# A change to a kernel

A Trainium2 kernel in raw Bass for eight cores. Each change is traced through the code before it is run; then its result is given, and at the end why.

## The inputs

From the reference program:

~~~python
D_MODEL = 2048
BATCH = 8
SEQ = 2048
DEPTH = 1
HEAD_DIM = 64
MIX_WIDTH = D_MODEL
DIFF_WIDTH = MIX_WIDTH // 2
DIFF_HEADS = DIFF_WIDTH // (2 * HEAD_DIM)
SWA_WIDTH = MIX_WIDTH - DIFF_WIDTH
SWA_Q_HEADS = SWA_WIDTH // HEAD_DIM
SWA_KV_HEADS = SWA_Q_HEADS // 4
SWA_GROUP = SWA_Q_HEADS // SWA_KV_HEADS
WINDOW = 128
Q_BLOCK = 128
D_FF = -(-8 * D_MODEL // (3 * 256)) * 256
RMS_EPS = 1e-5
DIFF_Q_COLS = DIFF_HEADS * 2 * HEAD_DIM
DIFF_K_COLS = DIFF_HEADS * 2 * HEAD_DIM
DIFF_V_COLS = DIFF_HEADS * 2 * HEAD_DIM
SWA_Q_COLS = SWA_Q_HEADS * HEAD_DIM
SWA_K_COLS = SWA_KV_HEADS * HEAD_DIM
SWA_V_COLS = SWA_KV_HEADS * HEAD_DIM
IN_COLS = DIFF_Q_COLS + DIFF_K_COLS + DIFF_V_COLS + SWA_Q_COLS + SWA_K_COLS + SWA_V_COLS
def setup_inputs(seed: int = 0) -> dict:
    key = jax.random.key(seed)
    ks = jax.random.split(key, 16)
    f32 = jnp.float32
    nrm = lambda k, shape, s: jax.random.normal(k, shape, f32) * s
    return {
        "x": nrm(ks[0], (BATCH, SEQ, D_MODEL), 1.0),
        "attn_norm_w": 1.0 + nrm(ks[1], (DEPTH, D_MODEL), 0.02),
        "w_in": nrm(ks[2], (DEPTH, D_MODEL, IN_COLS), D_MODEL ** -0.5),
        "lambda_q1": nrm(ks[3], (DEPTH, HEAD_DIM), 0.1),
        "lambda_k1": nrm(ks[4], (DEPTH, HEAD_DIM), 0.1),
        "lambda_q2": nrm(ks[5], (DEPTH, HEAD_DIM), 0.1),
        "lambda_k2": nrm(ks[6], (DEPTH, HEAD_DIM), 0.1),
        "subln_w": 1.0 + nrm(ks[7], (DEPTH, 2 * HEAD_DIM), 0.02),
        "sinks": nrm(ks[8], (DEPTH, SWA_Q_HEADS), 0.5),
        "w_out": nrm(ks[9], (DEPTH, MIX_WIDTH, D_MODEL), MIX_WIDTH ** -0.5),
        "ffn_norm_w": 1.0 + nrm(ks[10], (DEPTH, D_MODEL), 0.02),
        "w_gate": nrm(ks[11], (DEPTH, D_MODEL, D_FF), D_MODEL ** -0.5),
        "w_up": nrm(ks[12], (DEPTH, D_MODEL, D_FF), D_MODEL ** -0.5),
        "w_down": nrm(ks[13], (DEPTH, D_FF, D_MODEL), D_FF ** -0.5),
        "final_norm_w": 1.0 + nrm(ks[14], (D_MODEL,), 0.02),
    }
~~~

## The kernel

This version passes the check below. Parts that the changes do not touch are left out, as marked.

~~~python
import math
from dataclasses import dataclass, field
import numpy as np
import concourse.bass as bass
import concourse.mybir as mybir
from concourse.bass_utils import run_bass_kernel_spmd
F32 = mybir.dt.float32
BF16 = mybir.dt.bfloat16
AF = mybir.ActivationFunctionType
ALU = mybir.AluOpType
AX = mybir.AxisListType
S = 2048
D = 2048
NK = 16
GT = 512
EPS = 1e-5
LAMBDA_INIT = 0.8 - 0.6 * math.exp(-0.3 * 0)
SLOPE_D = [2.0 ** (-8.0 * (h + 1) / 8) for h in range(8)]
SLOPE_S = [2.0 ** (-8.0 * (h + 1) / 16) for h in range(16)]
NSLOT = 5
NOBF = 3
LAG = 2
THIRDS = [(0, 15), (15, 30), (30, 44)]
SPANS = [(t, 0, GT) for _ in range(2) for t in range(4)] + [(0, 0, GT), (1, 0, GT), (2, 0, GT), (3, 0, 256), (3, 256, GT)]
NSPAN = len(SPANS)
UNITS = ([("d", h) for h in range(7, 1, -1)] + [("w", c, i) for c in range(2) for i in range(4)]
         + [("d", 1), ("d", 0)])
KBUF = [0, 1, 0, 1, 0, 1] + [0] * 4 + [1] * 4 + [0, 1]
VBUF = [0, 0, 1, 1, 0, 0] + [1] * 8 + [0, 0]
VSET = {4: 2, 6: 4, 14: 3}
def heads_of(u):
    return [u[1], u[1]] if u[0] == "d" else [8 * u[1] + u[2], 8 * u[1] + 4 + u[2]]
def chunk_of(u):
    return u[1] if u[0] == "d" else 8 + 4 * u[1] + u[2]
def qk_columns():
    cols = [np.arange(128) + h * 128 for h in range(8)]
    cols += [np.arange(128) + 1024 + h * 128 for h in range(8)]
    for c in range(2):
        for i in range(4):
            a, b = 8 * c + i, 8 * c + 4 + i
            cols.append(np.concatenate([np.arange(64) + 3072 + a * 64, np.arange(64) + 3072 + b * 64]))
    cols += [np.arange(128) + 4096 + c * 128 for c in range(2)]
    return cols
def v_columns():
    cols = [np.concatenate([np.arange(128) + 2048 + h * 128 for h in (a, a - 1)]) for a in (7, 5, 3, 1)]
    return cols + [np.arange(256) + 4352]
def out_rows():
    rows = [np.arange(1024)]
    for c in range(2):
        for i in range(4):
            for hd in (8 * c + i, 8 * c + 4 + i):
                rows.append(1024 + hd * 64 + np.arange(64))
    return np.concatenate(rows)
# ... lines 54 to 77 left out
BIAS_G = [(h, dd) for h in range(7, 1, -1) for dd in range(-3, 13)]
BIAS_D = [(0, h, d) for h in (1, 0) for d in range(5)] + [(1, h, d) for h in range(16) for d in range(2)]
BIAS_AT = {("g",) + b: n for n, b in enumerate(BIAS_G)}
BIAS_AT.update({b: len(BIAS_G) + n for n, b in enumerate(BIAS_D)})
NBIAS = len(BIAS_AT)
def far(h, d):
    return d > 0 and SLOPE_D[h] * (128 * (d - 1) + 1) > 124.0
def items_of(u, g, job):
    T0 = 4 * g
    out = []
# ... lines 88 to 118 left out
class Plan:
# ... lines 120 to 123 left out
        self.jobs = []
# ... lines 125 to 135 left out
    def step(self, *s):
        self.steps.append(s)
    def bank(self):
        b = self.banks[self.turn % len(self.banks)]
        self.turn += 1
        return b
    def piece(self, *p):
        self.pieces.append(p)
        self.piece_last.append(-1)
        r = len(self.pieces) - 1
        slot = r if r <= NSLOT else (r - 1) % NSLOT
        self.slot.append(slot)
        self.slot_turn.append(self.slot[:r].count(slot) + 1)
        return r
    def follower(self, r):
        return None if r == NSLOT else r + NSLOT + (1 if r < NSLOT else 0)
    def begin(self, grp):
        n = len(self.groups)
        self.groups.append(grp)
        grp.bank = self.bank()
        grp.first = any(self.piece_last[r] < 0 for r in grp.pieces)
        kind = {"o": "x2", "d": "x2"}.get(grp.kind, grp.kind)
        self.empty[kind] += 1
        grp.seq = self.empty[kind]
        for r in grp.pieces:
            self.piece_last[r] = n
        return n
    def projections(self, units):
# ... lines 164 to 177 left out
        return out
    def whole(self, grp, empty=True):
        n = self.begin(grp)
        self.step("mm", n, 0, grp.count)
        if empty:
            self.step("ev", n)
        self.release(n)
        return n
    def release(self, n):
        for r in self.groups[n].pieces:
            if r in self.final and self.final[r] == id(self.groups[n]):
                if self.follower(r) is not None:
                    self.step("ld", self.follower(r))
    def stretch(self, groups):
        assert not self.rest
        self.rest = groups
        for grp in groups:
            for r in grp.pieces:
                self.final[r] = id(grp)
    def fill(self, cost):
        self.owed += cost
        while self.rest and self.owed >= 0.5:
            grp = self.rest[0]
            if self.done == 0:
                self.current = self.begin(grp)
                self.turned = 0
            k = min(grp.count - self.done, max(1, int(self.owed / grp.cost + 0.5)))
            ripe = [t for t in self.transposes if t[0] > 0]
            if ripe and self.turned < 2:
                at = grp.count * (2 + self.turned) // 4
                if self.done < at:
                    k = min(k, at - self.done)
                else:
                    self.transposes.remove(ripe[0])
                    self.step("tr", ripe[0][1], self.other_bank(grp.bank))
                    self.turned += 1
            self.step("mm", self.current, self.done, self.done + k)
            self.owed -= k * grp.cost
            self.done += k
            if self.done == grp.count:
                self.rest.pop(0)
                self.done = 0
                self.step("ev", self.current)
                self.release(self.current)
                self.after_group()
    def other_bank(self, b):
        return self.bank() if len(self.banks) > 2 else 1 - b
    def all_transposes(self):
        for t in self.transposes:
            self.step("tr", t[1], self.bank())
        self.transposes = []
    def after_group(self):
        for f in self.hooks:
            f()
    def flush(self):
        self.fill(1e6)
        self.owed = 0.0
    def run_jobs(self, jobs, reserve):
        lists = []
        for (n, g) in jobs:
            j = len(self.jobs)
            its = items_of(UNITS[n], g, j)
            first = len(self.items) + sum(len(x) for x in lists)
            lists.append(its)
            self.jobs.append((n, g, first, first + len(its) - 1))
        total = sum(len(x) for x in lists)
        work = sum((grp.count - (self.done if i == 0 else 0)) * grp.cost for i, grp in enumerate(self.rest))
        each = max(0.0, work - reserve * len(jobs)) / total
        boundary = min(reserve, work / len(jobs))
        for its in lists:
            for it in its:
                self.items.append(it)
                i = len(self.items) - 1
                self.step("qk", i)
                if i >= 1 and self.items[i - 1].masks:
                    self.step("mk", i - 1)
                self.fill(each / 2)
# ... lines 255 to 259 left out
    def pv(self, i, boundary):
        if self.items[i].first:
            self.fill(boundary)
        self.step("pv", i)
        if self.items[i].last:
            j = self.items[i].job
            self.step("f1", j)
            self.half_done.append(j)
            self.due.append([1, j])
    def rest_of_output(self):
        while self.half_done:
            self.step("f1b", self.half_done.pop(0))
    def later(self):
        for t in self.transposes:
            t[0] += 1
        for d in list(self.due):
            d[0] -= 1
            if d[0] < 0:
                self.due.remove(d)
                assert len(self.transposes) < NOBF
                self.step("f2", d[1])
                self.transposes.append([0, d[1]])
    def drain(self, last_masks=True):
        n = len(self.items)
        if self.items[n - 1].masks:
            self.step("mk", n - 1)
        for i in range(n - LAG, n):
            self.fill(3)
            self.later()
            self.pv(i, 6)
            self.fill(3)
            self.rest_of_output()
        for _ in range(3):
            self.fill(3)
            self.later()
    def build(self):
# ... lines 296 to 301 left out
        self.banks, self.turn = [0, 1], 0
        nu = len(UNITS)
        for s in range(nu - 2):
            self.stretch(self.projections([s + 1]))
            self.run_jobs([(s, g) for g in range(4)], 12 if UNITS[s][0] == "d" else 6)
            self.flush()
        p = self.projections([nu - 1])
# ... lines 309 to 315 left out
        self.flush()
        self.step("xa")
        self.outproj_a(nu)
        self.outproj_b()
        self.ffn(0)
        self.ffn(1)
    def opening(self):
        q, k = self.piece("wi", UNITS[0][1]), self.piece("wi", 8 + UNITS[0][1])
        v = [[self.piece("wv", a, half) for half in range(2)] for a in range(2)]
        for r in range(NSLOT + 1):
            self.step("ld", r)
        waiting = []
        for tg in range(4):
            gq, gk = Dense("q", UNITS[0][1], tg, [q]), Dense("k", 8 + UNITS[0][1], tg, [k])
            gv = [Dense("v", a, 2 * tg + i, v[a], 2 * a, count=32, cost=0.5) for a in range(2) for i in range(2)]
            if tg == 3:
                for grp in (gq, gk, gv[1], gv[3]):
                    for r in grp.pieces:
                        self.final[r] = id(grp)
            self.step("x", tg, 0)
            for n in waiting[:2]:
                self.step("ev", n)
            self.step("x", tg, 1)
            for n in waiting[2:]:
                self.step("ev", n)
            if tg == 0:
                waiting = [self.begin(gq), self.begin(gk)]
                for i in range(NK):
                    for n in waiting:
                        self.step("mm", n, i, i + 1)
                self.step("S", tg, self.bank())
                waiting.append(self.whole(gv[0], False))
                self.step("B", tg, self.bank())
                waiting += [self.whole(x, False) for x in gv[1:]]
            else:
                self.step("S", tg, self.bank())
                waiting = [self.whole(gq, False)]
                self.step("B", tg, self.bank())
                waiting += [self.whole(x, False) for x in [gk] + gv]
        for n in waiting:
            self.step("ev", n)
    def outproj_a(self, nu):
        while self.due:
            self.later()
        groups = []
        for d in range(NK):
            r = self.piece("wo", d)
            groups += [Dense("o", d, tg, [r], sid=4 + tg) for tg in range(2)]
        for grp in groups:
            for r in grp.pieces:
                self.final[r] = id(grp)
        self.hooks = [self.square_last]
        self.sums = []
        self.rest = groups[:12]
        self.all_transposes()
        self.run_jobs([(nu - 1, 3)], 12)
        self.drain()
        self.flush()
        self.banks = list(range(8))
        self.rest = groups[12:]
        for _ in range(3):
            self.fill(8)
            self.later()
        self.flush()
        self.step("xb")
        self.sums_out()
        self.hooks = []
        assert not self.transposes and not self.due
    def square_last(self):
        grp = self.groups[-1]
        self.step("sq", grp.sid, grp.a)
        self.sums_out()
        if grp.a:
            self.sums.append((grp.sid, grp.a))
    def sums_out(self):
        while self.sums:
            self.step("ac", *self.sums.pop(0))
    def outproj_b(self):
        groups = []
        for d in range(NK):
            r = self.piece("wo", d)
            groups += [Dense("o", d, tg, [r], sid=4 + tg) for tg in (2, 3)]
        self.stretch(groups)
        h2 = [(tg, k) for tg in (0, 1) for k in range(NK)]
        for n in range(32):
            self.fill(16)
            self.square_last()
            if n in (1, 2):
                self.step("S", 4 + n - 1, self.bank())
            if n in (3, 4):
                self.step("B", 4 + n - 3, self.bank())
            for _ in range(2):
                if n >= 4 and h2 and (h2[0][0] == 0 or n >= 5):
                    self.step("h2", *h2.pop(0))
            if n >= 3:
# ... lines 411 to 413 left out
    def ffn(self, half):
        tgs = (2 * half, 2 * half + 1)
        n = 0
        h2 = [(tg, k) for k in range(NK) for tg in (2, 3)] if half == 0 else []
        fo = [(8 + tg, d) for d in range(NK) for tg in (0, 1)] if half == 1 else []
        sid = 6 if half == 0 else 8
        for j in range(3):
# ... lines 421 to 423 left out
        for t, (f0, f1) in enumerate(THIRDS):
            for f in range(f0, f1):
                for kind in ("g", "u"):
# ... lines 427 to 430 left out
                    for grp in pair:
                        self.whole(grp)
                        count += 1
                        if count in (2, 3):
                            self.step("S", sid + count - 2, self.bank())
                        if count in (5, 6):
                            self.step("B", sid + count - 5, self.bank())
                        if count > 6 and h2:
                            self.step("h2", *h2.pop(0))
                            if len(h2) >= 3:
                                self.step("rl", 32 - len(h2) + 2)
                        if count > 6 and fo:
                            self.step("fo", *fo.pop(0))
                            if len(fo) % 2 == 0:
                                self.step("xr", 15 - len(fo) // 2)
                if half == 1 and t == 2 and f % 2:
                    self.step("lw", (f - f0) // 2)
            self.sums = []
            if half == 1 and t == 2:
                self.last_third()
                break
            for d in range(NK):
                r = self.piece("wd", d, t)
                pair = [Dense("d", d, tg, [r], count=f1 - f0, k0=t, sid=8 + tg) for tg in tgs]
                self.final[r] = id(pair[1])
                for grp in pair:
                    self.whole(grp)
                    if t == 2:
                        self.square_last()
            self.sums_out()
    def last_third(self):
        for d in range(7, NK):
            self.step("lw", d)
        fo = []
        for sid in range(10, NSPAN):
            tg, c0, c1 = SPANS[sid]
            for d in range(NK):
                self.whole(Dense("d", d, tg, [], count=14, k0=2, cols=(c0, c1), sid=sid))
                self.square_last()
                if sid > 10 and d == 1:
                    self.step("S", sid - 1, self.bank())
                if sid > 10 and d == 3:
                    self.step("B", sid - 1, self.bank())
                    fo += [(sid - 1, x) for x in range(NK)]
                if fo:
                    self.step("fo", *fo.pop(0))
                if fo and sid == 12:
                    self.step("fo", *fo.pop(0))
            self.sums_out()
        for f in fo:
            self.step("fo", *f)
        self.step("S", NSPAN - 1, self.bank())
        self.step("B", NSPAN - 1, self.bank())
        for d in range(NK):
            self.step("fo", NSPAN - 1, d)
def build_nc():
    nc = bass.Bass("TRN2", target_bir_lowering=False)
    PE, ACT, DVE, POOL, SP = nc.tensor, nc.scalar, nc.vector, nc.gpsimd, nc.sync
    plan = Plan()
    steps, groups, items, jobs, pieces = plan.steps, plan.groups, plan.items, plan.jobs, plan.pieces
    def din(name, shape):
        return nc.dram_tensor(name, shape, F32, kind="ExternalInput").ap()
# ... lines 493 to 500 left out
    out = nc.dram_tensor("out", [D, S], F32, kind="ExternalOutput").ap()
    x2s = nc.dram_tensor("x2s", [32, 128, GT], F32, kind="Internal").ap()
# ... lines 503 to 509 left out
    def at(name, shape, dt, offset):
        return nc.alloc_sbuf_tensor_at(name, shape, dt, offset=offset)
    hT = at("hT", [128, NK, S], BF16, at_a)
    X2 = at("X2", [128, NK, 1024], F32, at_a)
    stage = [at(f"stage{i}", [128, NK, GT], F32, at_b + i * 32768) for i in range(2)]
    OB = at("OB", [128, NK, S], BF16, at_b)
# ... lines 516 to 528 left out
    XS = at("XS", [128, 8, GT], F32, at_c + 16384)
    RS = at("RS", [128, 3, GT], F32, at_c + 39424)
# ... lines 531 to 534 left out
    def const(name, shape, dt):
        n = 2 if dt == BF16 else 4
        for q in shape[1:]:
            n *= q
        t = at(name, shape, dt, place["at"])
        place["at"] += (n + 31) // 32 * 32
        return t
# ... lines 542 to 568 left out
    ps = nc.alloc_psum_tensor("ps", [128, 8, GT], F32)
    def sem(name):
        return nc.alloc_semaphore(name)
    s_set_pool, s_set_dve, s_set_act = sem("s_set_pool"), sem("s_set_dve"), sem("s_set_act")
    s_par = sem("s_par")
    s_x = [[sem(f"s_x{i}{q}") for q in range(4)] for i in range(2)]
    s_w = [sem(f"s_w{i}") for i in range(NSLOT + 1)]
# ... lines 576 to 583 left out
    s_qk = sem("s_qk")
# ... lines 585 to 589 left out
    s_vev = sem("s_vev")
    s_exp = sem("s_exp")
    s_oT = sem("s_oT")
    s_sil = sem("s_sil")
# ... lines 594 to 598 left out
    s_dch = sem("s_dch")
    s_fr = sem("s_fr")
    s_vq = sem("s_vq")
    s_obf = sem("s_obf")
# ... lines 603 to 608 left out
    s_von = sem("s_von")
    exp_end, mk_end, diff_seq = [], [], {}
    ne = nm = 0
    for it in items:
        e = []
        for m in range(2):
            ne += len(it.exps)
            e.append(ne)
        exp_end.append(e)
        nm += 1 if it.masks else 0
        mk_end.append(nm)
    for j, (n, g, a, b) in enumerate(jobs):
        if UNITS[n][0] == "d":
            diff_seq[j] = len(diff_seq) + 1
    ac_done = [15, 30, 45, 60, 90, 90, 120, 120, 150, 150, 165, 180, 195]
    n_sum = {"q": s_qke, "k": s_qke, "v": s_vev, "o": s_x2, "d": s_x2, "g": s_sil, "u": s_glu}
    seq = {"q": 0, "v": 0, "o": 0, "g": 0, "u": 0}
    qk_ready, v_ready, x2_at = {}, {}, {}
    for s in steps:
        if s[0] == "ev":
# ... lines 629 to 632 left out
            if kind == "q":
                qk_ready[grp.kind, grp.a, grp.tg] = grp.seq
            if grp.kind == "o" or grp.kind == "d" and grp.k0 == 2:
                x2_at[grp.sid, grp.a] = grp.seq
            if kind == "v":
                v_ready[grp.a, grp.tg] = grp.seq
    last_of = {}
    for i, it in enumerate(items):
        for (kt, q, col) in it.blocks:
            last_of[it.job, q] = i
    def q_row(u):
        return u[1] if u[0] == "d" else 16 + 4 * u[1] + u[2]
    def k_row(u):
        return 8 + u[1] if u[0] == "d" else 24 + u[1]
    def v_set(u):
        return (7 - u[1]) // 2 if u[0] == "d" else 4
    def v_block(n, kt, m):
        u = UNITS[n]
        if u[0] == "d":
            return Vd[VBUF[n]][:, kt, 1 - u[1] % 2, :]
        return Vs[:, kt, 2 * u[1] + m, :]
    def pv_place(n, m, q):
        if UNITS[n][0] == "w":
            return 5 + m, q * 66
        return (5 + m, q * 130) if q < 3 else (7, m * 130)
    def tile_of(tg, d, c0=0, c1=GT):
        return X2[:, d, tg % 2 * GT + c0:tg % 2 * GT + c1]
    def acc_of(sid):
        tg, c0, c1 = SPANS[sid]
        return acc_in[tg % 2][:] if sid < 4 else rbc[:, 2 + tg % 2, c0:c1]
    def rbc_of(sid):
        tg, c0, c1 = SPANS[sid]
        return rbc[:, tg if sid < 4 else tg % 2, c0:c1]
    def kept(d, f):
        return OB[:, d % 8 * 2 + f // 7, d // 8 * 1024 + f % 7 * 128:d // 8 * 1024 + (f % 7 + 1) * 128]
    def score_bank(i, m):
        return 2 + (2 * i + m) % 3
    def slot(r):
        s = plan.slot[r]
        return wr[:, s, :] if s < NSLOT else wx[:]
    def pe_program():
        freed = [None] * 8
        st = {"tr": 0, "x2": 0, "glu": 0, "third": -1}
        def take(b, sem_, value):
            if freed[b] is not None:
                PE.wait_ge(*freed[b])
            freed[b] = (sem_, value)
        def inputs(n, grp, i):
            if grp.kind == "q" and grp.unit == 0:
                PE.wait_ge(s_hT, grp.tg * 16 + i + 1)
            if grp.kind == "o" and i == 0 and grp.a == 0 and grp.tg % 2 == 0:
                PE.wait_ge(s_oT, st["tr"])
            if grp.kind == "g" and i == 0 and grp.a == 0:
                PE.wait_ge(s_h2, 16 * (grp.tg + 1) if grp.tg < 2 else 64)
            if grp.kind == "d" and i == 0 and st["third"] != (grp.tg // 2, grp.k0):
                PE.wait_ge(s_glu, st["glu"] - 2)
            if grp.kind == "d" and i == grp.count - 1 and st["third"] != (grp.tg // 2, grp.k0):
                PE.wait_ge(s_glu, st["glu"])
                st["third"] = (grp.tg // 2, grp.k0)
        def dense(n, a, b):
            grp = groups[n]
            if a == 0:
                take(grp.bank, n_sum[grp.kind], grp.seq)
                if not grp.pieces and grp.sid == 10:
                    PE.wait_ge(s_wl[grp.a], 32)
                if grp.first:
                    for r in grp.pieces:
                        PE.wait_ge(s_w[plan.slot[r]], 16 * plan.slot_turn[r])
            for i in range(a, b):
                inputs(n, grp, i)
                w = slot(grp.pieces[i // 8 % 2 if grp.kind == "v" else 0]) if grp.pieces else None
                if grp.kind == "v":
                    j, k = i // 16, i % 16
                    t = (2 * grp.tg + j) * 128
                    ins = PE.matmul(out=ps[:, grp.bank, j * 256:(j + 1) * 256], lhsT=hT[:, k, t:t + 128],
                                    rhs=w[:, k % 8 * 256:(k % 8 + 1) * 256], start=(i == 0), stop=(k == 15),
                                    skip_group_check=True)
                else:
                    rhs = {"q": hT, "k": hT, "d": act}.get(grp.kind, OB)
                    c = (grp.tg % 2 if grp.kind == "d" else grp.tg) * GT
                    c0, c1 = grp.cols
                    ins = PE.matmul(out=ps[:, grp.bank, c0:c1],
                                    lhsT=w[:, i * 128:(i + 1) * 128] if grp.pieces else kept(grp.a, i),
                                    rhs=rhs[:, i, c + c0:c + c1], start=(i == 0), stop=(i == grp.count - 1))
                if i == grp.count - 1:
                    ins.then_inc(s_dg, 1)
            if grp.kind == "u" and b == grp.count:
                st["glu"] += 1
        def scores(i):
            it = items[i]
            n, g, first, last = jobs[it.job]
            u = UNITS[n]
            if it.first:
                PE.wait_ge(s_qke, max(qk_ready["q", q_row(u), g], qk_ready["k", k_row(u), g]))
            for m in range(2):
                take(score_bank(i, m), s_exp, exp_end[i][m])
            for x, (kt, q0, nq, col) in enumerate(it.mms):
                for m in range(2):
                    r = slice(m * 64, (m + 1) * 64)
                    c = (4 * g + q0) * 128
                    ins = PE.matmul(out=ps[:, score_bank(i, m), col:col + nq * 128],
                                    lhsT=Kb[KBUF[n]][r, kt * 128:(kt + 1) * 128],
                                    rhs=Qb[n % 2][r, c:c + nq * 128], start=True, stop=True)
                    if x == len(it.mms) - 1:
                        ins.then_inc(s_qk, 1)
        def values(i):
            it = items[i]
            n, g, first, last = jobs[it.job]
            u = UNITS[n]
            if it.first:
                for b in ((5, 6, 7) if u[0] == "d" else (5, 6)):
                    take(b, s_fr, it.job + 1)
                PE.wait_ge(s_vev, v_ready[v_set(u), 2 * g + 1])
                st["opened"] = set()
                if u[0] == "w":
                    PE.wait_ge(s_von, 3)
            if it.masks:
                PE.wait_ge(s_msk, mk_end[i])
            else:
                PE.wait_ge(s_exp, exp_end[i][1])
            for x, (kt, q, col) in enumerate(it.blocks):
                for m in range(2):
                    b, c = pv_place(n, m, q)
                    v = v_block(n, kt, m)
                    w = 130 if u[0] == "d" else 66
                    ins = PE.matmul(out=ps[:, b, c:c + w], lhsT=pT[:, i % 3, m, col:col + 128], rhs=v,
                                    start=b not in st["opened"], stop=last_of[it.job, q] == i, skip_group_check=True)
                    st["opened"].add(b)
            ins.then_inc(s_pv, 1)
        def transposes(j, b):
            n = jobs[j][0]
            st["tr"] += 1
            take(b, s_oT, st["tr"])
            if UNITS[n][0] == "d":
                PE.wait_ge(s_obf, diff_seq[j])
            else:
                PE.wait_ge(s_fr, j + 1)
            tp = ps[:, b, 0:256].bitcast(BF16)
            for q in range(4):
                ins = PE.transpose(out=tp[:, q * 128:(q + 1) * 128], in_=obf[:, j % NOBF, q, :], identity=ident[:])
            ins.then_inc(s_tr, 1)
        def sums(sid, b):
            acc = acc_of(sid)
            n = (SPANS[sid][2] - SPANS[sid][1]) // 128
            take(b, s_v, sid + 1)
            PE.wait_ge(s_ac, ac_done[sid])
            for j in range(n):
                ins = PE.matmul(out=ps[:, b, j:j + 1], lhsT=acc[:, j * 128:(j + 1) * 128], rhs=ones[:, 0:1],
                                start=(j == 0), stop=True, skip_group_check=True)
            ins.then_inc(s_S, 1)
        def spread(sid, b):
            take(b, s_rb, sid + 1)
            PE.wait_ge(s_rs, sid + 1)
            for j in range((SPANS[sid][2] - SPANS[sid][1]) // 128):
                ins = PE.matmul(out=ps[:, b, j * 128:(j + 1) * 128],
                                lhsT=rst[:, sid, j:j + 1].broadcast_to([128, 128]), rhs=identf[:],
                                start=(j == 0), stop=True, skip_group_check=True)
            ins.then_inc(s_B, 1)
        PE.wait_ge(s_set_pool, 12)
        PE.wait_ge(s_von, 2)
        for s in steps:
            if s[0] == "mm":
                dense(*s[1:])
            elif s[0] == "qk":
                scores(s[1])
            elif s[0] == "pv":
                values(s[1])
            elif s[0] == "tr":
                transposes(*s[1:])
            elif s[0] == "S":
                sums(*s[1:])
            elif s[0] == "B":
                spread(*s[1:])
    def act_program():
        st = {"e": 0, "ring": 0, "tr": 0}
        def exps(i):
            it = items[i]
            if i == 0:
                ACT.wait_ge(s_ac, 60)
            if i >= 3:
                ACT.wait_ge(s_pv, i - 2)
            for m in range(2):
                ACT.wait_ge(s_qk, 2 * i + m + 1)
                for (col, nc_, b) in it.exps:
                    ACT.activation(out=pT[:, i % 3, m, col:col + nc_], in_=ps[:, score_bank(i, m), col:col + nc_],
                                   func=AF.Exp, scale=0.125, bias=bias[:, b[m]:b[m] + 1]).then_inc(s_exp, 1)
        def square(sid, k, src):
            if k == 0:
                if sid >= 2:
                    ACT.wait_ge(s_S, min(sid - 1, 10))
                dst = acc_of(sid)
            else:
# ... lines 825 to 831 left out
        def empty(n):
            grp = groups[n]
            if grp.kind == "v":
                ACT.wait_ge(s_dg, n + 1)
                if grp.a < 2:
                    ACT.wait_ge(s_rs, grp.tg // 2 + 1)
                for j in range(2):
                    t = 2 * grp.tg + j
                    src = ps[:, grp.bank, j * 256:(j + 1) * 256]
                    if grp.a < 4:
                        dst, src = Vd[VBUF[grp.unit]][:, t, :, 0:128], src.rearrange("p (h e) -> p h e", h=2)
                    else:
                        dst, src = Vs[:, t, :, 0:64], src.rearrange("p (h e) -> p h e", h=4)
                    ins = ACT.activation(out=dst, in_=src, func=AF.Copy, scale=rst[:, t // 4, t % 4:t % 4 + 1])
                ins.then_inc(s_vev, 1)
            elif grp.kind == "g":
                ACT.wait_ge(s_dg, n + 1)
                if grp.seq > 2:
                    ACT.wait_ge(s_glu, grp.seq - 2)
                ACT.activation(out=sg[:, (grp.seq - 1) % 2, :], in_=ps[:, grp.bank, :],
                               func=AF.Silu).then_inc(s_sil, 1)
        def output(j, b):
            n, g, first, last = jobs[j]
            st["tr"] += 1
            ACT.wait_ge(s_tr, st["tr"])
            ACT.activation(out=OB[:, chunk_of(UNITS[n]), g * GT:(g + 1) * GT], in_=ps[:, b, 0:256].bitcast(BF16),
                           func=AF.Copy).then_inc(s_oT, 1)
        def constants():
            ACT.wait_ge(s_set_dve, 4)
            ACT.activation(out=lsm[:, 2:4], in_=lsm[:, 0:2], func=AF.Exp).then_inc(s_set_act, 1)
            ACT.wait_ge(s_set_pool, 12)
            for h in range(16):
                ACT.activation(out=sinkp[:, h:h + 1], in_=Td[:, 0:1], func=AF.Exp, scale=SLOPE_S[h],
                               bias=sinkbc[:, h:h + 1]).then_inc(s_set_act, 1)
        for s in steps:
            if s[0] == "x":
                for k in range(8 * s[2], 8 * s[2] + 8):
                    if k % 4 == 0:
                        ACT.wait_ge(s_x[s[1] % 2][k // 4], 16 * (s[1] // 2 + 1))
                    square(s[1], k, stage[s[1] % 2][:, k, :])
                if s[1:] == (0, 1):
# ... lines 873 to 890 left out
                    ACT.wait_ge(s_h2, 32)
                elif sid in (8, 9):
                    ACT.wait_ge(s_h2, 64)
                elif sid >= 10:
                    ACT.wait_ge(s_fo, 32)
                ACT.activation(out=rbc_of(sid), in_=ps[:, b, 0:SPANS[sid][2] - SPANS[sid][1]],
                               func=AF.Copy).then_inc(s_rb, 1)
    def dve_program():
        st = {"sq": 0, "ac": 0, "dch": 0, "h2": 0, "x2": {}}
        sq_at = {}
        def chained(ins):
            ins.then_inc(s_dch, 1)
            st["dch"] += 1
        def add_square(sid, k):
            DVE.wait_ge(s_sq, sq_at[sid, k])
            if st["ac"]:
                DVE.wait_ge(s_ac, st["ac"])
            r = st["ac"]
            acc = acc_of(sid)
            src = sq_in[:, r % 3, :] if sid < 4 else sqr[:, r % 2, SPANS[sid][1]:SPANS[sid][2]]
            st["ac"] += 1
            DVE.tensor_tensor(out=acc, in0=acc, in1=src, op=ALU.add).then_inc(s_ac, 1)
        def prepare(tg, half):
            for k in range(8 * half, 8 * half + 8):
                if k % 4 == 0:
                    DVE.wait_ge(s_x[tg % 2][k // 4], 16 * (tg // 2 + 1))
                DVE.tensor_scalar(out=hT[:, k, tg * GT:(tg + 1) * GT], in0=stage[tg % 2][:, k, :],
                                  scalar1=nw[:, 0, k:k + 1], scalar2=None, op0=ALU.mult).then_inc(s_hT, 1)
                st["sq"] += 1
                sq_at[tg, k] = st["sq"]
                if k >= 2:
                    add_square(tg, k - 1)
            if half:
                add_square(tg, NK - 1)
        def empty(n):
            grp = groups[n]
            if grp.kind in ("v", "g"):
                return
            src = ps[:, grp.bank, grp.cols[0]:grp.cols[1]]
            if grp.kind in ("q", "k"):
                if grp.unit == 0:
                    DVE.wait_ge(s_rb, grp.tg + 1)
                DVE.wait_ge(s_dg, n + 1)
                dst = Qb[grp.unit % 2] if grp.kind == "q" else Kb[KBUF[grp.unit]]
                DVE.tensor_tensor(out=dst[:, grp.tg * GT:(grp.tg + 1) * GT], in0=src, in1=rbc[:, grp.tg, :],
                                  op=ALU.mult).then_inc(s_qke, 1)
            elif grp.kind == "u":
                if grp.seq == 1:
                    for i in range(8):
                        DVE.wait_ge(s_xt[i], 64)
                DVE.wait_ge(s_sil, grp.seq)
                DVE.wait_ge(s_dg, n + 1)
                f = grp.a - THIRDS[grp.a // 15][0]
                DVE.tensor_tensor(out=act[:, f, grp.tg % 2 * GT:(grp.tg % 2 + 1) * GT],
                                  in0=sg[:, (grp.seq - 1) % 2, :], in1=src, op=ALU.mult).then_inc(s_glu, 1)
            else:
                if grp.kind == "o" and grp.tg >= 2:
                    j = 2 * grp.a + grp.tg - 2
                    DVE.wait_ge(s_xl[j % 8], 16 * (j // 8 + 1))
                    dst = XS[:, j % 8, :]
                else:
                    dst = tile_of(grp.tg, grp.a, *grp.cols)
                    before = st["x2"].get((grp.tg, grp.a))
                    if before:
                        DVE.wait_ge(s_x2, before)
                    else:
                        DVE.wait_ge(s_xa[grp.a], 16 if grp.tg < 2 else 32)
                    st["x2"][grp.tg, grp.a] = grp.seq
                DVE.wait_ge(s_dg, n + 1)
                DVE.tensor_tensor(out=dst, in0=src, in1=dst, op=ALU.add).then_inc(s_x2, 1)
        def mask(i):
            it = items[i]
            DVE.wait_ge(s_exp, exp_end[i][1])
            for x, (col, nb, which) in enumerate(it.masks):
                tile = (maskC if which == "C" else maskP)[:]
                for m in range(2 if nb > 1 else 1):
# ... lines 967 to 975 left out
        def diff_output(j, last):
# ... lines 977 to 990 left out
            for q in range(4):
                src = o6[:, q, 0:128] if q < 3 else o7[:, 1, 0:128]
                ins = DVE.scalar_tensor_tensor(out=ost[:, q, :], in0=src, scalar=rn[:, q:q + 1], in1=ost[:, q, :],
                                               op0=ALU.mult, op1=ALU.add)
            ins.then_inc(s_fr, 1)
        def head_squares(j):
            DVE.wait_ge(s_fr, j + 1)
            chained(DVE.tensor_tensor(out=sqo[:], in0=ost[:], in1=ost[:], op=ALU.mult))
            DVE.wait_ge(s_dch, st["dch"])
            chained(DVE.tensor_reduce(out=ssq[:], in_=sqo[:], axis=AX.X, op=ALU.add))
            DVE.wait_ge(s_dch, st["dch"])
            DVE.tensor_scalar(out=vq[:], in0=ssq[:], scalar1=1.0 / 128, scalar2=EPS, op0=ALU.mult,
                              op1=ALU.add).then_inc(s_vq, 1)
        def window_output(j, u, last):
# ... lines 1005 to 1014 left out
            for m in range(2):
                ins = DVE.tensor_tensor(out=obf[:, j % NOBF, :, m * 64:(m + 1) * 64], in0=o[m][:, :, 0:64],
                                        in1=rden[:, m, :].unsqueeze(2).broadcast_to([128, 4, 64]), op=ALU.mult)
            ins.then_inc(s_fr, 1)
        def normalised(j):
            DVE.wait_ge(s_rq, diff_seq[j])
            if j >= NOBF:
                DVE.wait_ge(s_tr, j - 2)
            for q in range(4):
                ins = DVE.scalar_tensor_tensor(out=obf[:, j % NOBF, q, :], in0=ost[:, q, :], scalar=rq[:, q:q + 1],
                                               in1=sublnbc, op0=ALU.mult, op1=ALU.mult)
            ins.then_inc(s_obf, 1)
# ... lines 1027 to 1040 left out
        def final(sid, d):
            tg, c0, c1 = SPANS[sid]
            if d == 0:
                DVE.wait_ge(s_rb, sid + 1)
            DVE.wait_ge(s_x2, x2_at[sid, d])
            dst = tile_of(tg, d, c0, c1)
            DVE.scalar_tensor_tensor(out=dst, in0=dst, scalar=nw[:, 2, d:d + 1], in1=rbc_of(sid),
                                     op0=ALU.mult, op1=ALU.mult).then_inc(s_fo, 1)
# ... lines 1049 to 1078 left out
        for s in steps:
# ... lines 1080 to 1093 left out
            elif s[0] == "f1":
                n, g, first, last = jobs[s[1]]
                if UNITS[n][0] == "d":
                    diff_output(s[1], last)
                else:
                    window_output(s[1], UNITS[n], last)
            elif s[0] == "f1b":
                if s[1] in diff_seq:
# ... lines 1102 to 1108 left out
            elif s[0] == "ac":
                add_square(*s[1:])
            elif s[0] == "h2":
                ffn_input(*s[1:])
            elif s[0] == "fo":
                final(*s[1:])
    def pool_program():
        st = {"set": 0}
        def made(ins):
            ins.then_inc(s_set_pool, 1)
            st["set"] += 1
        def selected(tile, op, fill, base_, pattern, cm):
            POOL.wait_ge(s_set_pool, st["set"])
            made(POOL.affine_select(out=tile[:], in_=tile[:], compare_op=op, fill=fill, base=base_, pattern=pattern,
                                    channel_multiplier=cm))
        def source(name, a, *more):
            if name == "wi":
                return wi[a], 2048
            if name == "wv":
                return wv[a, more[0]], 2048
            if name == "wd":
                f0, f1 = THIRDS[more[0]]
                return wd[a][:, f0 * 128:f1 * 128], (f1 - f0) * 128
            return {"wo": wo, "wg": wg, "wu": wu}[name][a], 2048
        def load(r):
            if r >= len(pieces):
                return
            if r > NSLOT:
                POOL.wait_ge(s_dg, plan.piece_last[before[r]] + 1)
            src, n = source(*pieces[r])
            POOL.dma_start(out=slot(r)[:, 0:n], in_=src).then_inc(s_w[plan.slot[r]], 16)
        def load_kept(d):
            if d == 0:
                POOL.wait_ge(s_dg, last_in[0] + 1)
            if d == 8:
                POOL.wait_ge(s_dg, last_in[1] + 1)
            for h in range(2):
                f0 = (THIRDS[2][0] + 7 * h) * 128
                c = d // 8 * 1024
                POOL.dma_start(out=OB[:, d % 8 * 2 + h, c:c + 896], in_=wd[d][:, f0:f0 + 896]).then_inc(s_wl[d], 16)
        before = {plan.follower(r): r for r in range(len(pieces))}
        last_in = [max(n for n, grp in enumerate(groups) if grp.kind == "u" and grp.tg // 2 == h) for h in range(2)]
        load(0)
        load(1)
        made(POOL.memset(ident[:], 0.0))
        selected(ident, ALU.not_equal, 1.0, 0, [[-1, 128]], 1)
        made(POOL.memset(identf[:], 0.0))
        selected(identf, ALU.not_equal, 1.0, 0, [[-1, 128]], 1)
        made(POOL.memset(ones[:], 1.0))
        made(POOL.memset(nh[:], -0.5))
        made(POOL.memset(maskC[:], 1.0))
        selected(maskC, ALU.is_ge, 0.0, 0, [[1, 128]], -1)
        made(POOL.memset(maskP[:], 1.0))
        selected(maskP, ALU.is_ge, 0.0, -1, [[-1, 128]], 1)
        made(POOL.iota(Tg[:], pattern=[[-128, 16]], base=128, channel_multiplier=1,
                       allow_small_or_imprecise_dtypes=True))
        made(POOL.iota(Td[:], pattern=[[-128, 5]], base=-64, channel_multiplier=1,
                       allow_small_or_imprecise_dtypes=True))
        for i in range(2):
            POOL.memset(Vd[i][:, :, :, 128:130], 1.0).then_inc(s_von, 1)
        POOL.wait_ge(s_x[0][3], 16)
        for r in range(2, NSLOT + 1):
            load(r)
        last3 = max(b for (n, g, a, b) in jobs if n == 3)
        first4 = min(j for j, (n, g, a, b) in enumerate(jobs) if n == 4)
        for s in steps:
            if s[0] == "ld" and s[1] > NSLOT:
                load(s[1])
            elif s[0] == "S":
                POOL.wait_ge(s_v, s[1] + 1)
                n = (SPANS[s[1]][2] - SPANS[s[1]][1]) // 128
                POOL.tensor_tensor(out=rst[:, s[1], 0:n], in0=vv[:, s[1], 0:n], in1=nh[:, 0:n],
                                   op=ALU.pow).then_inc(s_rs, 1)
            elif s[0] == "lw":
                load_kept(s[1])
            elif s[0] == "f1b":
                j = s[1]
                if j in diff_seq:
                    POOL.wait_ge(s_vq, diff_seq[j])
                    POOL.tensor_tensor(out=rq[:], in0=vq[:], in1=nh[:], op=ALU.pow).then_inc(s_rq, 1)
                if j == first4:
                    POOL.wait_ge(s_pv, last3 + 1)
                    POOL.memset(Vs[:, :, :, 64:66], 1.0).then_inc(s_von, 1)
    def sp_program():
        st = {"fo": 0, "sq": 64}
        sq_at = {}
        def x_load(tg):
            if tg == 1:
                SP.wait_ge(s_x[0][3], 16)
            if tg >= 2:
                SP.wait_ge(s_hT, 16 * (tg - 1))
                SP.wait_ge(s_sq, 16 * (tg - 1))
            for q in range(4):
                SP.dma_start(out=stage[tg % 2][:, 4 * q:4 * q + 4, :],
                             in_=xT_k[:, 4 * q:4 * q + 4, tg * GT:(tg + 1) * GT]).then_inc(s_x[tg % 2][q], 16)
        def second_half_x(j):
            d, tg = j // 2, 2 + j % 2
            if j >= 8:
                SP.wait_ge(s_xt[j % 8], 16 * (j // 8))
                SP.wait_ge(s_sq, sq_at[(j - 8) // 2, 2 + j % 2])
            SP.dma_start(out=XS[:, j % 8, :],
                         in_=xT[d * 128:(d + 1) * 128, tg * GT:(tg + 1) * GT]).then_inc(s_xl[j % 8], 16)
        SP.dma_start(out=par[:], in_=params).then_inc(s_par, 16)
        x_load(0)
        for tg in range(1, 4):
            x_load(tg)
        for s in steps:
            if s[0] == "xa":
                SP.wait_ge(s_dg, 144)
                for d in range(NK):
                    SP.dma_start(out=X2[:, d, :], in_=xT[d * 128:(d + 1) * 128, 0:1024]).then_inc(s_xa[d], 16)
            elif s[0] == "xb":
                SP.wait_ge(s_pv, len(items))
                for j in range(8):
                    second_half_x(j)
            elif s[0] == "xl":
                if s[1] < 32:
                    second_half_x(s[1])
            elif s[0] == "sq":
                sid, d = s[1:]
                st["sq"] += 1
                if sid in (6, 7):
                    j = 2 * d + sid - 6
                    sq_at[d, sid - 4] = st["sq"]
                    SP.wait_ge(s_x2, x2_at[sid, d])
                    SP.dma_start(out=x2s[j], in_=XS[:, j % 8, :]).then_inc(s_xt[j % 8], 16)
            elif s[0] == "rl":
                j = s[1]
                SP.wait_ge(s_xt[j % 8], 16 * (j // 8 + 1))
                if j < 3:
                    SP.wait_ge(s_tr, 64)
                else:
                    SP.wait_ge(s_h2, 32 + j - 2)
                SP.dma_start(out=RS[:, j % 3, :], in_=x2s[j]).then_inc(s_rl[j % 3], 16)
            elif s[0] == "fo":
                sid, d = s[1:]
                tg, c0, c1 = SPANS[sid]
                st["fo"] += 1
                SP.wait_ge(s_fo, st["fo"])
                SP.dma_start(out=out[d * 128:(d + 1) * 128, tg * GT + c0:tg * GT + c1],
                             in_=tile_of(tg, d, c0, c1)).then_inc(s_st[d] if sid < 10 else s_sl, 16)
            elif s[0] == "xr":
                d = s[1]
                SP.wait_ge(s_st[d], 32)
                SP.dma_start(out=X2[:, d, :].rearrange("p (t n) -> p t n", t=2),
                             in_=x2s[2 * d:2 * d + 2].rearrange("j p n -> p j n")).then_inc(s_xa[d], 16)
        for d in range(NK):
            SP.wait_ge(s_st[d], 32)
        SP.wait_ge(s_sl, 16 * 16 * (NSPAN - 10))
    pe_program()
    act_program()
# ... lines 1260 to 1263 left out
_NC_CACHE = {}
def kernel(x, attn_norm_w, w_in, lambda_q1, lambda_k1, lambda_q2, lambda_k2, subln_w, sinks, w_out,
# ... lines 1266 to 1269 left out
    def by_column(w, cols):
        return w[:, cols].reshape(-1, 128, len(cols)).transpose(1, 0, 2).reshape(128, -1)
    vset = [by_column(w_in, c) for c in v_columns()]
    norms = [f(attn_norm_w)[0], f(ffn_norm_w)[0], f(final_norm_w)]
    small = [f(a)[0] for a in (sinks, subln_w, lambda_q1, lambda_k1, lambda_q2, lambda_k2)]
    shared = {
# ... lines 1276 to 1281 left out
        "params": f(np.concatenate([w.reshape(16, 128).T for w in norms] + [np.tile(v, (128, 1)) for v in small], axis=1)),
# ... lines 1283 to 1290 left out
~~~

## The check

Each version is built for the chip and then run in the instruction-level simulator with its race detector on. The run must end, and the outputs must be finite and agree with the reference within bounds. A version can fail by a data race, a semaphore race, a deadlock, NaN or inf, wrong values, a read of memory that it has not written, or a refusal by the build. The simulator fills memory that was never written with NaN and refuses most reads of bytes that still belong to an earlier tile.

## Change 1, to the kernel above

~~~diff
--- before.py
+++ after.py
@@ -343,10 +343,17 @@
                 for i in range(NK):
                     for n in waiting:
                         self.step("mm", n, i, i + 1)
+                waiting.append(self.whole(gv[0], False))
                 self.step("S", tg, self.bank())
-                waiting.append(self.whole(gv[0], False))
+                waiting.append(self.whole(gv[1], False))
                 self.step("B", tg, self.bank())
-                waiting += [self.whole(x, False) for x in gv[1:]]
+                waiting += [self.whole(x, False) for x in gv[2:]]
+            elif tg == 1:
+                waiting = [self.whole(gq, False)]
+                self.step("S", tg, self.bank())
+                waiting.append(self.whole(gk, False))
+                self.step("B", tg, self.bank())
+                waiting += [self.whole(x, False) for x in gv]
             else:
                 self.step("S", tg, self.bank())
                 waiting = [self.whole(gq, False)]
@@ -372,6 +379,7 @@
         self.drain()
         self.flush()
         self.banks = list(range(8))
+        self.step("wide")
         self.rest = groups[12:]
         for _ in range(3):
             self.fill(8)
@@ -724,8 +732,11 @@
             u = UNITS[n]
             if it.first:
                 PE.wait_ge(s_qke, max(qk_ready["q", q_row(u), g], qk_ready["k", k_row(u), g]))
-            for m in range(2):
-                take(score_bank(i, m), s_exp, exp_end[i][m])
+            if i >= 2:
+                PE.wait_ge(s_exp, exp_end[i - 1][0])
+            elif i == 0:
+                for m in range(3):
+                    take(2 + m, s_exp, 1)
             for x, (kt, q0, nq, col) in enumerate(it.mms):
                 for m in range(2):
                     r = slice(m * 64, (m + 1) * 64)
@@ -740,11 +751,14 @@
             n, g, first, last = jobs[it.job]
             u = UNITS[n]
             if it.first:
-                for b in ((5, 6, 7) if u[0] == "d" else (5, 6)):
-                    take(b, s_fr, it.job + 1)
+                if it.job:
+                    PE.wait_ge(s_fr, it.job)
+                else:
+                    for b in (5, 6, 7):
+                        take(b, s_fr, 1)
                 PE.wait_ge(s_vev, v_ready[v_set(u), 2 * g + 1])
                 st["opened"] = set()
-                if u[0] == "w":
+                if u[0] == "w" and jobs[it.job - 1][0] != n and UNITS[n - 1][0] == "d":
                     PE.wait_ge(s_von, 3)
             if it.masks:
                 PE.wait_ge(s_msk, mk_end[i])
@@ -791,6 +805,11 @@
         PE.wait_ge(s_set_pool, 12)
         PE.wait_ge(s_von, 2)
         for s in steps:
+            if s[0] == "wide":
+                for b in (2, 3, 4):
+                    freed[b] = (s_exp, exp_end[-1][1])
+                for b in (5, 6, 7):
+                    freed[b] = (s_fr, len(jobs))
             if s[0] == "mm":
                 dense(*s[1:])
             elif s[0] == "qk":
@@ -918,10 +937,11 @@
                                   scalar1=nw[:, 0, k:k + 1], scalar2=None, op0=ALU.mult).then_inc(s_hT, 1)
                 st["sq"] += 1
                 sq_at[tg, k] = st["sq"]
-                if k >= 2:
+                if k >= 2 and (tg or k < 8):
                     add_square(tg, k - 1)
             if half:
-                add_square(tg, NK - 1)
+                for k in range(NK - 1 if tg else 7, NK):
+                    add_square(tg, k)
         def empty(n):
             grp = groups[n]
             if grp.kind in ("v", "g"):
@@ -1166,8 +1186,9 @@
                        allow_small_or_imprecise_dtypes=True))
         for i in range(2):
             POOL.memset(Vd[i][:, :, :, 128:130], 1.0).then_inc(s_von, 1)
-        POOL.wait_ge(s_x[0][3], 16)
         for r in range(2, NSLOT + 1):
+            if r % 2 == 0:
+                POOL.wait_ge(s_x[0][1 + r // 2], 16)
             load(r)
         last3 = max(b for (n, g, a, b) in jobs if n == 3)
         first4 = min(j for j, (n, g, a, b) in enumerate(jobs) if n == 4)
@@ -1194,7 +1215,7 @@
         sq_at = {}
         def x_load(tg):
             if tg == 1:
-                SP.wait_ge(s_x[0][3], 16)
+                SP.wait_ge(s_w[3], 16)
             if tg >= 2:
                 SP.wait_ge(s_hT, 16 * (tg - 1))
                 SP.wait_ge(s_sq, 16 * (tg - 1))
~~~

### Trace

1. The diff, hunk by hunk.
 - `opening`: for tg 0, gv[0] goes before S and gv[1] between S and B. tg 1 gets its own order: gq, S, gk, B, v. PSUM banks, `s_dg`, `s_qke`, `s_vev`.
 - `outproj_a`: new step "wide".
 - `scores`: two `take` calls become one `s_exp` wait for i >= 2 and three takes at i == 0. Banks 2 to 4.
 - `values`: takes on banks 5 to 7 become `PE.wait_ge(s_fr, it.job)`, and the `s_von` wait happens once.
 - `pe_program`: "wide" sets `freed` for banks 2 to 7.
 - `prepare`: for tg 0 the square additions of the second half go last. `s_ac`, `sq_in`.
 - Pool: pieces 2 to 5 wait on `s_x[0][2]` and `s_x[0][3]`. SP: `x_load(1)` waits on `s_w[3]`.

2. Opening banks. Each tg calls `bank()` eight times (q, k, S, B, four v), so with eight banks (the list's setting is in a left-out line) tg 0 gives q 0, k 1, gv0 2, S 3, gv1 4, B 5, gv2 6, gv3 7. tg 1 gives q 0, S 1, k 2, B 3, v 4 to 7. Does each new user wait for the old one? `dense`, `sums` and `spread` all still call `take`, which waits on the stored pair whatever the order. Group numbers still match finishing order: gq and gk are interleaved but end as 0 and 1, and the v groups follow. `s_dg` waits of n + 1 hold.

3. Can the new tg 1 order deadlock? k in bank 2 waits `s_vev` 1, which ACT gives in `for n in waiting[2:]` after x(1,1). That evacuation needs `s_rs` 1, from Pool's S step after sum 0. PE issued sum 0 and spread 0 in tg 0, so nothing waits on PE's tg 1 k. S in bank 1 waits `s_qke` for gk of tg 0, which DVE evacuates after `s_rb` 1. ACT's copy for B of tg 0 comes before x(1,0). No cycle. hT coverage for k and v comes from gq, which is ahead of them on PE and waits `s_hT` up to tg*16 + 16.

4. `prepare` for tg 0. Half 0: k = 2 to 7 add squares 1 to 6. Half 1: the condition `tg or k < 8` is false, then `range(7, NK)` adds 7 to 15. The total is 15, matching `ac_done[0]` = 15, in the same order, so `r % 3` still names the right slot. Could ACT and DVE lock? DVE's products in half 1 wait only on `s_x`, so DVE reaches the additions without ACT's later squares; the squares' own ring wait is in left-out lines, and the additions then free the slots in order.

5. Pool and SP waits. r = 2 waits `s_x[0][2]`, r = 4 waits `s_x[0][3]`; both come from `x_load(0)`, issued with no wait. Piece 3 then loads, and `x_load(1)` passes on `s_w[3]` >= 16. The second load into slot 3 waits `s_dg` for the last user of piece 3, in tg 3, which needs x of tg 1, so the wait cannot be met by another increment. stage[1] has no earlier user. Closed.

6. `values`. Before, banks 5 and 6 held (s_fr, job) from the previous job, so a wait for `it.job` is the same number. Bank 7 formerly waited for the last "d" job, an earlier or equal number. At job 0, `take` on 5, 6, 7 still waits for the opening users. `s_von` 3: the first "w" unit is n = 6, `UNITS[5]` is "d" and the previous job has n = 5, so its g = 0 job waits; later PE work follows in order. Closed.

7. "wide". After `drain` every pv is issued; `exp_end[-1][1]` is the last exp count and `len(jobs)` the last `s_fr`. Meanwhile `self.banks` is [0, 1] and `other_bank` gives `1 - b`, so no dense group touched banks 2 to 7. Stale entries are replaced by sufficient ones.

8. `scores`. `score_bank(i, m)` is 2 + (2i + m) % 3. With t = 2i + m, the previous user of a bank is t - 3: for m = 0 that is item i - 2, m = 1; for m = 1 it is item i - 1, m = 0. Middle trip, i = 5: t = 10 and 11, banks 3 and 4, previous users t = 7 (item 3, m 1) and t = 8 (item 4, m 0). The wait for `exp_end[4][0]` covers both, since the count rises in order. The last trip is the same.

9. First trips. i = 0: m 0 uses bank 2, m 1 uses bank 3; the three takes wait for the opening's users of 2, 3 and 4. i = 1: t = 2 gives bank 4, already cleared at i = 0; t = 3 gives bank 2. Bank 2 holds item 0's m = 0 scores, so `exp_end[0][0]` is needed. The code has `if i >= 2` and `elif i == 0`: item 1 executes no wait at all. The removed `take(score_bank(1, 1), s_exp, ...)` waited on the pair item 0 had stored.

10. Does something else order item 1 after the exp of item 0? Between qk 0 and qk 1 the plan emits `self.fill(each / 2)` and the left-out lines of `run_jobs`; `LAG = 2` indicates the pv of item 0 comes no sooner than item 2, and `drain` starts pv at n - LAG, which agrees. The fill's dense groups use banks 0 and 1 and wait on `s_v` or `s_qke` pairs and `s_w`. Those unit-1 q and k groups are evacuated by DVE, which does not wait on `s_exp` there, as `mk` of item 0 comes after qk 1. `it.first` waits on `s_qke` only. Nothing carries `s_exp` to PE.

11. Timing. ACT's `exps(0)` must first wait `s_ac` 60 and finish the tg 3 v evacuations queued ahead, whereas PE needs only the first of them (bank 4's take) before item 0. So PE's matmul for item 1, m = 1 writes `ps[:, 2, ...]` with start=True while ACT is still to read item 0's scores there. The Trainium skill's PSUM page says a TensorE write and a ScalarE access to one bank and quadrant at once is a collision, and nothing here separates them.

12. Weighing. The reorderings, Pool and SP waits, and "wide" all close. The missing wait at i = 1 is an unordered write over a live read of bank 2, on every schedule, at the start of attention. Wrong scores would follow, but the race detector should meet the access pair first. The forecast is a data race in PSUM bank 2.

Verdict before the run: it fails with a data race (chance of passing: 4 in 100).

### Result

The version failed with a data race.

~~~text
PsumBankConflict: PSUM bank conflict (core 0): PE WRITE(ps) and the earlier PE WRITE(ps) both use PSUM bank 2, partitions 0-31, and nothing orders them: the earlier instruction is PE instruction #673 and engine PE is only synchronized with PE instructions through #576. PSUM collision: two Tensor Engine matmuls from different row tiles (stationary operands at SBUF partitions 0 and 64, tiling mode 64x128) write the same PSUM bank quadrant (partitions 0-127 and 0-127) without ordering. The PE array runs different row tiles of one tiling mode concurrently; on trn2 this is NRT error 1004 (PSUM_COLLISION) at 4 or more fp32 columns per matmul and silently wrong sums at 1-2 columns.
Prior Instruction I-872 :  PE Matmult out=[dt.float32@ps_set+1024:[[4096, 128], [1, 512]]] in=[dt.bfloat16@Q0_48_set:[[2048, 64], [1, 512]], dt.bfloat16@K0_50_set:[[2048, 64], [1, 128]]] start_tensor_calc=True stop_tensor_calc=True tile_size=(64, 128) tile_position=(0, 0)  update:S[s_qk]++1
Current Instruction I-879 :  PE Matmult out=[dt.float32@ps_set+1024:[[4096, 128], [1, 384]]] in=[dt.bfloat16@Q0_48_set+131200:[[2048, 64], [1, 384]], dt.bfloat16@K0_50_set+131200:[[2048, 64], [1, 128]]] start_tensor_calc=True stop_tensor_calc=True tile_size=(64, 128) tile_position=(64, 0) 
~~~

## Trying a fix

Step 9 found it. I-872 is item 0, m = 0, in bank 2 (offset 1024 = 2 * 512, row tile 0); I-879 is item 1, m = 1, row tile 64. At `i == 1` the repair must supply the missing wait for `exp_end[0][0]`, which orders both writes and ACT's read.

~~~diff
--- before.py
+++ after.py
@@ -733,5 +733,5 @@
             if it.first:
                 PE.wait_ge(s_qke, max(qk_ready["q", q_row(u), g], qk_ready["k", k_row(u), g]))
-            if i >= 2:
+            if i >= 1:
                 PE.wait_ge(s_exp, exp_end[i - 1][0])
             elif i == 0:
~~~

Item 1 now waits until ACT has read bank 2, and that read follows item 0's m = 0 matmuls through `s_qk`. Bank 4 was cleared at item 0. ACT needs only item 0's scores to raise the count, so no cycle arises. Later items already wait for both predecessors. What remains is a later fault hidden by this stop, in `values`, "wide" or left-out lines; the trace closes the printed ones. Chance of passing: 92 in 100.

The patched version passed the check.

The run confirms that the added wait at item 1 closes the reported pair and that no further fault shows in the simulator; the patched version was not run on a chip. The patch cures the fault and adds no order that the kernel lacked before the change: item 1 had that wait then. It gives up no part of the change, and no other printed place needs mending. The other hunks were not run alone, so none is proven separately. One sentence of the try is too narrow: for item 0 ACT also waits for `s_ac` 60 and first finishes the evacuations queued ahead. PE's `sums` for tg 3 already waits for `s_ac` 60, and the groups being evacuated were issued before item 0, so there is still no cycle.

## Why change 1 failed

The deciding rule, in the message and on the Trainium skill's PSUM page, is that matmuls of different row tiles of one tiling mode may not write one bank and quadrant unordered; PE's own queue order is not enough. Before the change, the `take` at item 1 protected these lines: a matmul's `s_qk` increment let ACT read, and `s_exp` then released PE. A chip would be harmed too: besides a possible collision, item 1 could overwrite scores that ACT has still to read.

The trace in hindsight. The forecast was right; step 9 decided it. The reported pair is PE against PE; steps 11 and 12 named only PE's write against ACT's read, from the same missing wait.

Step 2 holds for what it covers: the opening's bank users are `dense`, `sums` and `spread`, which all still call `take`; `scores` and `values`, which no longer take on every use, are steps 6, 8 and 9.

Steps 2 and 10 rested in part on left-out lines (the bank list, `run_jobs`), step 4 on the squares' ring wait. The pass of the patched version supports steps 2 to 8 in the simulator; the ACT overwrite was not run separately.

To carry over. When a per-bank wait is replaced by one indexed on the loop counter, list which earlier use each of the first items displaces, here item 1 in a three-bank rotation. Remember that PE's queue order does not cover two row tiles of one tiling mode writing the same quadrant of one PSUM bank.
